# A change to a kernel

A Trainium2 kernel in Tile. Each change is traced through the code before it is run; then its result is given, and at the end why.

## The inputs

From the reference program:

~~~python
D_MODEL = 1024
BATCH = 1
SEQ = 256
DEPTH = 2
HEAD_DIM = 64
ROPE_THETA = 10000.0
RMS_EPS = 1e-6
QBLK = 128
NEG_INF = -1e30
GRID_W = 64
NA_HEADS = 8
NA_ROWS = 8
NA_COLS = 16
NA_WIDTH = NA_HEADS * HEAD_DIM
MLA_HEADS = 8
MLA_Q_RANK = 256
MLA_KV_RANK = 128
MLA_NOPE = 64
MLA_ROPE = 32
MLA_V = 64
DIL_PAIRS = ((128, 1), (512, 4), (2048, 16))
DIL_GROUPS = len(DIL_PAIRS)
DIL_HEADS = D_MODEL // HEAD_DIM
D_FF = 4 * D_MODEL
N_EVEN = (DEPTH + 1) // 2
N_ODD = DEPTH // 2
EVEN_IN = 3 * NA_WIDTH + MLA_Q_RANK + MLA_KV_RANK + MLA_ROPE
EVEN_MIX = NA_WIDTH + MLA_HEADS * MLA_V
ODD_IN = DIL_GROUPS * 3 * DIL_HEADS * HEAD_DIM
ODD_MIX = DIL_HEADS * HEAD_DIM
kernel_name = "hybrid_na_mla_dilated_encoder"
_drawn_inputs = setup_inputs
def setup_inputs(seed: int = 0) -> dict:
    key = jax.random.key(seed)
    ks = jax.random.split(key, 16)
    f32 = jnp.float32
    def nrm(k, shape, scale):
        return jax.random.normal(k, shape, f32) * scale
    return {
        "x": nrm(ks[0], (BATCH, SEQ, D_MODEL), 1.0),
        "norm_mix": 1.0 + nrm(ks[1], (DEPTH, D_MODEL), 0.1),
        "norm_mlp": 1.0 + nrm(ks[2], (DEPTH, D_MODEL), 0.1),
        "norm_final": 1.0 + nrm(ks[3], (D_MODEL,), 0.1),
        "ev_w_in": nrm(ks[4], (N_EVEN, D_MODEL, EVEN_IN), D_MODEL ** -0.5),
        "ev_rpb": nrm(ks[5], (N_EVEN, NA_HEADS, 2 * NA_ROWS - 1, 2 * NA_COLS - 1), 0.5),
        "ev_q_norm": 1.0 + nrm(ks[6], (N_EVEN, MLA_Q_RANK), 0.1),
        "ev_w_uq": nrm(ks[7], (N_EVEN, MLA_Q_RANK, MLA_HEADS * (MLA_NOPE + MLA_ROPE)), MLA_Q_RANK ** -0.5),
        "ev_kv_norm": 1.0 + nrm(ks[8], (N_EVEN, MLA_KV_RANK), 0.1),
        "ev_w_ukv": nrm(ks[9], (N_EVEN, MLA_KV_RANK, MLA_HEADS * (MLA_NOPE + MLA_V)), MLA_KV_RANK ** -0.5),
        "ev_w_o": nrm(ks[10], (N_EVEN, EVEN_MIX, D_MODEL), EVEN_MIX ** -0.5),
        "od_w_in": nrm(ks[11], (N_ODD, D_MODEL, ODD_IN), D_MODEL ** -0.5),
        "od_w_o": nrm(ks[12], (N_ODD, ODD_MIX, D_MODEL), ODD_MIX ** -0.5),
        "mlp_w1": nrm(ks[13], (DEPTH, D_MODEL, D_FF), D_MODEL ** -0.5),
        "mlp_w2": nrm(ks[14], (DEPTH, D_FF, D_MODEL), D_FF ** -0.5),
    }
def setup_inputs(seed=0):
    import zlib
    import numpy as np
    out = dict(_drawn_inputs(seed))
    spreads = {}
    factors = {'ev_q_norm': 5.2, 'ev_kv_norm': 3.392}
    for name, (base, spread) in spreads.items():
        noise = np.random.default_rng([zlib.crc32(name.encode()), seed]).standard_normal(out[name].shape)
        drawn = base * np.exp(spread * noise) if base else spread * noise
        out[name] = __import__('jax').numpy.asarray(drawn.astype(out[name].dtype))
    for name, factor in factors.items():
        out[name] = (out[name] * factor).astype(out[name].dtype)
    return out
~~~

## The kernel

This version passes the check below. Parts that the changes do not touch are left out, as marked.

~~~python
from contextlib import ExitStack
import numpy as np
import concourse.bass as bass
import concourse.tile as tile
from concourse import mybir
from concourse.masks import make_identity
from concourse._compat import with_exitstack
F32 = mybir.dt.float32
F32R = mybir.dt.float32r
AF = mybir.ActivationFunctionType
ALU = mybir.AluOpType
ENG = mybir.EngineType
PSUM = bass.MemoryType.PSUM
P = 128
D = 1024
KT = D // P
T = 256
NT = T // P
HD = 64
GRID_W = 64
NEG = -1e30
EPS = 1e-6
CV = 416 + 512
MLA_SCALE = (64 + 32) ** -0.5
WCH = 2048
WBUFS = 3
RAWBUFS = 4
BLK = 512
LOAD_AHEAD = 4
SPLIT_AHEAD = 2
WPARTS = 4
NORM_PRIO = 300
@with_exitstack
def trunk(ctx, tc, a, out):
    nc = tc.nc
    const = ctx.enter_context(tc.tile_pool(name="const", bufs=1))
    act = ctx.enter_context(tc.tile_pool(name="act", bufs=1))
    work = ctx.enter_context(tc.tile_pool(name="work", bufs=2))
    wraw = ctx.enter_context(tc.tile_pool(name="wraw", bufs=RAWBUFS))
    wsp = ctx.enter_context(tc.tile_pool(name="wsp", bufs=WBUFS))
    ps = ctx.enter_context(tc.tile_pool(name="ps", bufs=4, space=PSUM))
    def scratch(shape, name):
        n = int(np.prod(shape))
        v = work.tile([P, 512], F32, tag="scratch", name=name, bufs=12)[:, :n]
        if len(shape) == 2:
            v = v.rearrange("p (a b) -> p a b", b=shape[1])
        return v
    def half_tile(pool, name, bufs, tag="half"):
        return pool.tile([P, KT, T], F32R, tag=tag, name=name, bufs=bufs)
    def quarter_pair(name):
        return [act.tile([P, KT // 2, T], F32R, tag="quarter", name=name + v, bufs=4) for v in "hl"]
    def bank(tag):
        return ps.tile([P, 512], F32, tag=tag, name=tag)
    x = act.tile([P, KT, T], F32, name="x")
    warm = const.tile([P, 512], mybir.dt.bfloat16, name="warm")
    nc.vector.memset(warm, 0.0)
    idle = bank("acc")
    def keep_warm(n):
        for _ in range(n):
            nc.tensor.matmul(idle, warm[:, 0:P], warm, start=True, stop=True)
    keep_warm(8)
    gains = const.tile([P, 4 * KT], F32, name="gains")
    nc.scalar.dma_start(gains, a["gains"])
    ident = const.tile([P, P], F32, name="ident")
    make_identity(nc, ident)
    mhalf = const.tile([P, 1], F32, name="mhalf")
    nc.gpsimd.memset(mhalf, -0.5)
    table = const.tile([P, 1], F32, name="table")
    nc.scalar.activation(table, mhalf, AF.Copy)
    mean = const.tile([P, P], F32, name="mean")
    nc.gpsimd.memset(mean, 1.0 / D)
    specs = []
    def plan(name, n):
        for j in range(a[name].shape[0]):
            specs.append((a[name][j], n, WPARTS, False))
    def plan_mlp(layer):
        up = [(a["w1"][layer, j], WCH, 2, False) for j in range(16)]
        down = [(a["w2"][layer, j], WCH, 2, j < 14) for j in range(16)]
        specs.extend(up[:3])
        for j in range(13):
            specs.extend((down[j], up[j + 3]))
        specs.extend(down[13:])
# ... lines 83 to 96 left out
    def load_weight(pieces=1, before=lambda i: None):
        j = state["loaded"]
        src, n, _, seven = specs[j]
        if seven:
            blocks = src.rearrange("p (b n) -> p b n", n=BLK)
            sums = state["pool"].tile([P, 2, BLK], F32, tag="sum", name="sum", bufs=3)
# ... lines 103 to 106 left out
        raw = wraw.tile([P, WCH], F32, tag="raw", name="raw")
# ... lines 108 to 112 left out
        state["loaded"] = j + 1
    def cut(j, i, n):
        w = specs[j][1] // n
        return slice(i * w, (i + 1) * w)
    def split_piece(eng=None):
# ... lines 118 to 120 left out
        if i == 0:
            parts[j][1:3] = (wsp.tile([P, WCH], F32R, tag=v, name=v) for v in ("whi", "wlo"))
# ... lines 123 to 130 left out
    def more_sums(part):
        raw, sums = part[0].rearrange("p (b n) -> p b n", n=BLK), part[3]
        every = state["pool"].tile([P, BLK], F32, tag="every", name="every", bufs=1)
        nc.vector.tensor_tensor(raw[:, 3, :], sums[:, 1, :], raw[:, 0, :], op=ALU.add)
        nc.vector.tensor_tensor(every, raw[:, 3, :], raw[:, 1, :], op=ALU.add)
        part.append(every)
    def split_sums(part):
        _, hi, lo, sums, every = part
        more = [state["pool"].tile([P, 3, BLK], F32R, tag=v, name=v, bufs=2) for v in ("sumh", "suml")]
        split(*(t[:, 0:2, :] for t in more), sums)
        split(*(t[:, 2, :] for t in more), every)
        return [[z[:, b * BLK:(b + 1) * BLK] for b in range(4)] + [t[:, b, :] for b in range(3)] for z, t in zip((hi, lo), more)]
    def prefetch(loads, splits):
        while state["loaded"] < min(loads, len(specs)):
            load_weight()
        while state["split"] < (min(splits, len(specs)), 0):
            split_piece()
    def weight():
        j = state["used"]
        prefetch(j + 1, j + 1)
        prefetch(j + LOAD_AHEAD, j + SPLIT_AHEAD)
        state["used"] = j + 1
        return parts.pop(j)[1:3]
    def split(hi, lo, src, eng=None):
        a = nc.scalar.copy(hi, src).ins
        return a, (eng or nc.vector).tensor_tensor(lo, src, hi.bitcast(F32), op=ALU.subtract).ins
    def mm3(o, sh, sl, mh, ml, first, last):
        nc.tensor.matmul(o, sh, mh, start=first, stop=False)
        nc.tensor.matmul(o, sh, ml, start=False, stop=False)
        nc.tensor.matmul(o, sl, mh, start=False, stop=last)
    def two_heads(o, hi, lo, ts):
        for n, (y, z) in enumerate(((hi, hi), (hi, lo), (lo, hi))):
            for j in range(2):
                pb = slice(64 * j, 64 * j + 64)
                nc.tensor.matmul(o[j], y[pb, 0, ts], z[pb, 1, :], start=n == 0, stop=n == 2)
    def weave(main, side, lead=0):
        done = 0
        for i, step in enumerate(main):
            step()
            while done < len(side) and done * (len(main) - lead) < (i + 1 - lead) * len(side):
                side[done]()
                done += 1
    def tok(t):
        return slice(t * P, (t + 1) * P)
    def rsqrt(ss, tag):
        r = work.tile([P, 1], F32, tag="rstd" + tag, name="rstd")
        nc.gpsimd.tensor_tensor(r, ss, mhalf, op=ALU.pow)
        return r
    def two(z):
        return z.rearrange("p (f n) -> p f n", f=2)
    def prepare(k, n, xT, ts=slice(0, T)):
        v, hi, lo, gk = x[:, k, ts], xT[0][:, k, ts], xT[1][:, k, ts], gains[:, n * KT + k:n * KT + k + 1]
        return (lambda: nc.scalar.activation(hi, v, AF.Copy, scale=gk).ins,
                lambda: nc.vector.scalar_tensor_tensor(lo, v, gk, hi.bitcast(F32), ALU.mult, ALU.subtract).ins)
    def add_squares(b, s):
        q = scratch([2, T], "q") if b else two(s)
        nc.scalar.activation(q, x[:, 2 * b:2 * b + 2, :], AF.Square)
        if b:
            nc.vector.tensor_tensor(two(s), two(s), q, op=ALU.add)
        if b == 3:
            return nc.vector.tensor_tensor(s[:, 0:T], s[:, 0:T], s[:, T:2 * T], op=ALU.add).ins
    def columns(s):
        pr = bank("w")
        for t in range(NT):
            nc.tensor.matmul(pr[:, t:t + 1], s[:, tok(t)], mean[:, 0:1], start=True, stop=True)
        ms = work.tile([P, NT], F32, tag="ms", name="ms")
        nc.vector.tensor_scalar(ms, pr[:, 0:NT], EPS, None, ALU.add)
        return ms
    def rstd(s):
        r = work.tile([P, NT], F32, tag="rstd", name="rstd")
        nc.gpsimd.tensor_tensor(r, columns(s), mhalf.broadcast_to([P, NT]), op=ALU.pow)
        return r
    def inverse_columns(s):
        inv = columns(s)
        nc.vector.reciprocal(inv, inv)
        return inv
    def diagonal(r, t):
        dg = work.tile([P, P], F32, tag="diag", name="diag")
        nc.vector.tensor_scalar(dg, ident, r[:, t:t + 1], float(D), ALU.mult, ALU.mult)
        return dg
    def as_row(dg):
        pr = bank("w")
        for t in range(NT):
            nc.tensor.matmul(pr[:, tok(t)], mean, dg[t], start=True, stop=True)
        return pr[:, 0:T]
    def column(r, t):
        return r[:, t:t + 1]
    def sum_tile():
        return work.tile([P, 2 * T], F32, tag="squares", name="squares", bufs=1)
    def run_all(steps):
        for s in steps:
            s()
# ... lines 223 to 235 left out
    def open_accs():
        return [bank("acc") for _ in range(4)]
    def onto(accs, w, c, v, m, first, last, fbs):
        for fb in fbs:
            cs = slice(c + fb * P, c + fb * P + P)
            o = accs[fb // 2][:, (fb % 2) * T:(fb % 2) * T + T]
            mm3(o, w[0][:, cs], w[1][:, cs], m[0][v], m[1][v], first and fb % 2 == 0, last and fb % 2 == 1)
    ALL = slice(None)
    def out_steps(accs, mixed, wo, k):
        def step(fbs):
            if k // 2 not in wo:
                wo[k // 2] = weight()
            onto(accs, wo[k // 2], (k % 2) * D, (ALL, k % 4), mixed[k // 4], k == 0, k == KT - 1, fbs)
        return [lambda fbs=fbs: step(fbs) for fbs in (range(0, 4), range(4, 8))]
    def out_last(accs, mixed, wo):
        def step(b):
            for k in (6, 7):
                if 3 not in wo:
                    wo[3] = weight()
                onto(accs, wo[3], (k % 2) * D, (ALL, k % 4), mixed[k // 4], False, k == KT - 1, (2 * b, 2 * b + 1))
        return [lambda b=b: step(b) for b in range(4)]
    SEVEN = (("P1", 5, 0), ("P2", 4, 1), ("Q3", 0, 2), ("Q6", 1, 3), ("Q5", 3, 4), ("Q7", 2, 5), ("Q4", 6, 6))
    EIGHT = {"P2": ((1, 0), (0, 1)), "Q3": ((1, 3), (0, 2)), "C22": ((3, 3), (2, 2)), "Q4": ((3, 0), (2, 1))}
    def mlp(mp, xT, s, apart=(), beside=lambda j, p: None):
        hs = {}
        quarters = [act.tile([P, KT // 2, T], F32R, tag="quarter", name="hh", bufs=4) for _ in range(3)]
        def up(j, pu):
# ... lines 263 to 272 left out
            h = mp.tile([P, 8, P], F32, tag="h", name="h", bufs=1)
            nc.scalar.activation(h[:, 4:8, :].rearrange("p (t f) n -> p f t n", f=2), r.rearrange("p (f t n) -> p f t n", f=2, t=2), AF.Square)
            hh = quarters[j % 3].rearrange("p a (b n) -> p (a b) n", n=P)
            hl = mp.tile([P, 7, P], F32R, tag="hl", name="hl", bufs=3)
# ... lines 277 to 284 left out
        def down(j, m):
            wh, wl = weight()
            hh, hl = hs[j]
            first = j == 0
            for n, i, b in SEVEN:
                end = j == 13 and (n not in EIGHT or n in apart)
                mm3(m[n], hh[:, i, :], hl[:, i, :], wh[b], wl[b], first, end)
                if n == "Q3":
                    beside(j, m["C22"])
# ... lines 294 to 301 left out
        tail = {j: weight() for j in (14, 15)}
        def last(n, o=None, c=slice(0, BLK)):
            o = m[n] if o is None else o
            new = n == "C22" or n in apart
            for j, w in tail.items():
                for i, (at, b) in enumerate(EIGHT[n]):
                    wh, wl = (z[:, b * BLK + c.start:b * BLK + c.stop] for z in w)
                    mm3(o, hs[j][0][:, at, :], hs[j][1][:, at, :], wh, wl, new and (j, i) == (14, 0), (j, i) == (15, 1))
        return m, last, inv
    def onto_tokens(o, m, scale, v, op=ALU.add):
        nc.vector.scalar_tensor_tensor(o, m, scale, v, ALU.mult, op)
    def mlp_between(mp, xT, s):
        state["pool"] = mp
        return mlp(mp, xT, s)
    def turn_over(m, last, inv, n):
# ... lines 317 to 319 left out
        y = {}
        def turn(t, h, pt):
            with tc.high_priority(NORM_PRIO):
                for k in range(4):
                    nc.tensor.transpose(pt[:, k * P:(k + 1) * P], y[t, h][:, k * P:(k + 1) * P], ident)
                v = x[:, 4 * h:4 * h + 4, tok(t)]
                nc.vector.tensor_tensor(v, pt.rearrange("p (k n) -> p k n", k=4), v, op=ALU.add)
                for k in range(4 * h, 4 * h + 4):
                    done = [step() for step in prepare(k, n, xT, tok(t))]
            if (t, h) == (1, 0):
                with tc.issue_after(done[0]), tc.issue_after(done[1]):
                    for b in range(4):
                        add_squares(b, s)
        def step(o, name, scale, v, op=ALU.add):
            with tc.high_priority(NORM_PRIO):
                onto_tokens(o, m[name], scale, v, op)
            return o
        sc = lambda: scratch([512], "y")
        last("P2")
        p0, p1 = sc(), sc()
        nc.scalar.activation(p0, m["P1"], AF.Copy, scale=i0)
        nc.scalar.activation(p1, m["P1"], AF.Copy, scale=i1)
        y[0, 0] = step(sc(), "P2", i0, p0)
        v0 = step(sc(), "Q6", i0, p0, ALU.subtract)
# ... lines 344 to 356 left out
    def finish(mp, xT, s):
        state["pool"] = mp
        HALF = [slice(0, 512), slice(512, D)]
        xt = []
        v = {}
        def tokens_first(j, pt):
            if j % 2 == 0 and 2 <= j < 10:
                t, h = divmod(j // 2 - 1, 2)
                if not xt:
                    spare = act.tile([P, KT // 2, T], F32R, tag="quarter", name="xt0", bufs=4)
                    xt.extend((spare.bitcast(F32).rearrange("p k n -> p (k n)"), mp.tile([P, D], F32, name="xt1")))
                v[t, h] = xt[t][:, HALF[h]]
                for k in range(4):
                    nc.tensor.transpose(pt[:, k * P:(k + 1) * P], x[:, 4 * h + k, tok(t)], ident)
                nc.scalar.copy(v[t, h], pt)
        m, last, inv = mlp(mp, xT, s, ("Q4",), tokens_first)
        i0, i1 = (column(inv, t) for t in range(NT))
        g = [scratch([512], "gain") for _ in HALF]
        for h, cs in enumerate(HALF):
            nc.sync.dma_start(g[h], a["norm_final"][cs].partition_broadcast(P))
        def square_sum(z, o):
            nc.scalar.activation(scratch([z.shape[-1]], "junk"), z, AF.Square, scale=D ** -0.5, accum_out=o)
        last("P2")
        p0, w1 = scratch([512], "p0"), scratch([512], "w1")
        nc.scalar.activation(p0, m["P1"], AF.Copy, scale=i0)
        nc.scalar.activation(w1, m["P1"], AF.Copy, scale=i1)
        for o, op in (((0, 0), ALU.add), ((0, 1), ALU.subtract)):
            nc.vector.tensor_tensor(v[o], v[o], p0, op=op)
        onto_tokens(v[0, 0], m["P2"], i0, v[0, 0])
# ... lines 386 to 389 left out
        ss = work.tile([P, 4], F32, tag="ssf", name="ss")
        for h in range(2):
            square_sum(v[0, h], ss[:, h:h + 1])
        onto_tokens(w1, m["Q6"], i1, w1, ALU.subtract)
        onto_tokens(w1, m["Q7"], i1, w1)
        nc.vector.tensor_tensor(v[1, 1], v[1, 1], w1, op=ALU.add)
        onto_tokens(v[1, 1], m["Q5"], i1, v[1, 1])
        nc.vector.tensor_tensor(v[1, 0], v[1, 0], w1, op=ALU.subtract)
        onto_tokens(v[1, 0], m["Q4"], i1, v[1, 0])
        last("C22")
        nc.vector.tensor_scalar(ss[:, 2:3], ss[:, 0:1], ss[:, 1:2], EPS, ALU.add, ALU.add)
        r = rsqrt(ss[:, 2:3], "x")
        for h, cs in enumerate(HALF):
            y = scratch([512], "y")
            nc.vector.scalar_tensor_tensor(y, v[0, h], r, g[h], ALU.mult, ALU.mult)
            nc.sync.dma_start(out[0:P, cs], y)
        ss = work.tile([P, 4], F32, tag="ssf", name="ss")
        xg = [scratch([512], "xg") for _ in range(2)]
        onto_tokens(v[1, 1], m["C22"], i1, v[1, 1])
        square_sum(v[1, 1], ss[:, 0:1])
        nc.vector.tensor_tensor(xg[1], v[1, 1], g[1], op=ALU.mult)
        for i, c in enumerate((slice(0, 256), slice(256, 512))):
            o = bank("w")[:, 0:256]
            last("Q4", o, c)
            z = v[1, 0][:, c]
            onto_tokens(z, o, i1, z)
            if i == 0:
                square_sum(z, ss[:, 1:2])
            else:
                nc.vector.tensor_scalar(ss[:, 2:3], ss[:, 0:1], ss[:, 1:2], EPS, ALU.add, ALU.add)
                nc.vector.tensor_tensor_reduce(out=scratch([256], "junk"), in0=z, in1=z, op0=ALU.mult, op1=ALU.add,
                                               scale=1.0 / D, scalar=ss[:, 2:3], accum_out=ss[:, 3:4])
            nc.vector.tensor_tensor(xg[0][:, c], z, g[0][:, c], op=ALU.mult)
        r = rsqrt(ss[:, 3:4], "x")
        nc.vector.tensor_scalar(xg[1], xg[1], r, None, ALU.mult)
        nc.sync.dma_start(out[P:T, HALF[1]], xg[1])
        nc.scalar.activation(xg[0], xg[0], AF.Copy, scale=r)
        nc.scalar.dma_start(out[P:T, HALF[0]], xg[0])
    def even(ep):
        xT = xh, xl = half_tile(act, "xh", 2), half_tile(act, "xl", 2)
        def load_x(k, n):
            nc.sync.dma_start(x[:, k:k + n, :], a["x"][:, k:k + n, :])
        load_weight(4, lambda i: load_x(i // 2, 1) if i % 2 == 0 else None)
        load_weight(2, lambda i: load_x(2 + i, 1))
        load_x(4, 4)
        for _ in range(3):
            load_weight(2)
        both = ep.tile([P, 2, T], F32, name="both")
        cosr = ep.tile([P, NT, 32], F32, name="cosr")
        sinr = ep.tile([P, NT, 32], F32, name="sinr")
        gc = ep.tile([P, 384], F32, name="gc")
        def small_loads():
            nc.sync.dma_start(cosr, a["cos_r"])
            nc.sync.dma_start(sinr, a["sin_r"])
            nc.sync.dma_start(gc[:, 0:256], a["q_norm"].partition_broadcast(P))
            nc.sync.dma_start(gc[:, 256:384], a["kv_norm"].partition_broadcast(P))
        def rope(dst, src, n, cos, sin, half):
            w = 2 * half
            t1, t2 = scratch([n, w], "r1"), scratch([n, w], "r2")
            nc.vector.tensor_tensor(t1, src, cos.unsqueeze(1).broadcast_to([P, n, w]), op=ALU.mult)
            for lo, hi in ((0, half), (half, w)):
                nc.vector.tensor_tensor(t2[:, :, lo:hi], src[:, :, half - lo:half - lo + half],
                                        sin[:, lo:hi].unsqueeze(1).broadcast_to([P, n, half]), op=ALU.mult)
            nc.vector.tensor_tensor(dst, t1, t2, op=ALU.add)
        cT_h, cT_l = quarter_pair("c")
        kpe = ep.tile([P, NT, 32], F32, name="kpe")
        vna = ep.tile([P, NT, 512], F32, name="vna")
        def first_products(o, k, c0, n):
            w = held[k // 2]
            ws = slice((k % 2) * CV + c0, (k % 2) * CV + c0 + n)
            for t in range(NT):
                mm3(o[t][:, 0:n], xh[:, k, tok(t)], xl[:, k, tok(t)], w[0][:, ws], w[1][:, ws], k == 0, k == KT - 1)
        CQ = ((0, 256), (256, 384))
        def c_squares(t):
            for i, (c0, c1) in enumerate(CQ):
                nc.scalar.activation(scratch([c1 - c0], "junk"), pc[t][:, c0:c1], AF.Square, accum_out=cs[:, i, t:t + 1])
        def c_norms():
            rr, rc = (work.tile([P, n], F32, tag=tg, name=tg, bufs=1) for tg, n in (("crr", NT), ("crc", 2 * NT)))
            rc = rc.rearrange("p (i t) -> p i t", i=2)
            nc.vector.tensor_tensor(rr, r, r, op=ALU.mult)
            for i, (c0, c1) in enumerate(CQ):
                nc.vector.scalar_tensor_tensor(cs[:, i, :], cs[:, i, :], 1.0 / (c1 - c0), rr, ALU.mult, ALU.mult)
            nc.vector.tensor_scalar(cs, cs, EPS, None, ALU.add)
            nc.gpsimd.tensor_tensor(rc, cs, mhalf.unsqueeze(1).broadcast_to([P, 2, NT]), op=ALU.pow)
            nc.vector.tensor_tensor(rc, rc, r.unsqueeze(1).broadcast_to([P, 2, NT]), op=ALU.mult)
            steps = []
            for t in range(NT):
                cn = scratch([384], "cn")
                for i, (c0, c1) in enumerate(CQ):
                    nc.vector.scalar_tensor_tensor(cn[:, c0:c1], pc[t][:, c0:c1], rc[:, i, t:t + 1], gc[:, c0:c1], ALU.mult, ALU.mult)
                kp = scratch([32], "kp")
                nc.vector.tensor_scalar(kp, pc[t][:, 384:416], column(r, t), None, ALU.mult)
                rope(kpe[:, t, :].unsqueeze(1), kp.unsqueeze(1), 1, cosr[:, t, :], sinr[:, t, :], 16)
                def step(t=t, cn=cn):
                    pt = bank("w")
                    for k in range(3):
                        nc.tensor.transpose(pt[:, k * P:(k + 1) * P], cn[:, k * P:(k + 1) * P], ident)
                    split(cT_h[:, 0:3, tok(t)], cT_l[:, 0:3, tok(t)], pt[:, 0:384].rearrange("p (k n) -> p k n", k=3))
                steps.append(step)
            return steps
        held = {}
        pc, pv = [bank("acc") for _ in range(NT)], [bank("acc") for _ in range(NT)]
        cs = work.tile([P, 2 * NT], F32, tag="cs", name="cs", bufs=1).rearrange("p (i t) -> p i t", i=2)
        s = sum_tile()
        def feature(k):
            run_all(prepare(k, 0, xT))
        def weights(k):
            for _ in range(WPARTS // 2):
                done = split_piece()
            held[k // 2] = parts[k // 2][1:]
            return done
# ... lines 501 to 527 left out
        with tc.issue_after(ins[0]), tc.issue_after(ins[1]):
# ... lines 529 to 531 left out
            for t in range(NT):
                nc.scalar.activation(vna[:, t, :], pv[t], AF.Copy, scale=column(r, t))
        qk = {}
        def qk_steps(c):
            hold = {}
            def step(f, half):
                if not hold:
                    hold["w"], hold["p"] = weight(), bank("acc" if c else "w")
                (wh, wl), pq = hold["w"], hold["p"]
                for k in range(4 * half, 4 * half + 4):
                    ws = slice(k * 256 + f * P, k * 256 + f * P + P)
                    mm3(pq[:, f * T:(f + 1) * T], wh[:, ws], wl[:, ws], xh[:, k, :], xl[:, k, :], k == 0, k == KT - 1)
                if f == 1 and half == 1:
                    th, tl = (ep.tile([P, 2, T], F32R, tag=n, name=n, bufs=2) for n in ("qk_h", "qk_l"))
                    q32 = scratch([2, T], "q32")
                    nc.vector.tensor_tensor(q32, pq.rearrange("p (f n) -> p f n", f=2), both, op=ALU.mult)
                    split(th, tl, q32)
                    qk[c] = th, tl
            return [lambda f=f, h=h: step(f, h) for f in range(2) for h in range(2)]
        vml = ep.tile([P, NT, 512], F32, name="vml")
        mT = {}
        def heads_transposed(n, t, h, src):
            pt = bank("w")
            for i in range(4):
                nc.tensor.transpose(pt[0:96, i * P:(i + 1) * P], src[:, i, :], ident)
            hs = slice(4 * h, 4 * h + 4)
            split(mT[n][0][0:96, hs, tok(t)], mT[n][1][0:96, hs, tok(t)], pt[0:96].rearrange("p (i n) -> p i n", i=4))
        def uq_steps():
            hold, src = {}, {}
            def gemm(t, h):
                if not hold:
                    hold["w"] = weight()
                    mT["q"] = half_tile(ep, "qh", 2, "mq"), half_tile(ep, "ql", 2, "mq")
                wh, wl = hold["w"]
                pq = bank("acc")
                for k in range(2):
                    ws = slice(k * 768 + h * 384, k * 768 + h * 384 + 384)
                    mm3(pq[:, 0:384], cT_h[:, k, tok(t)], cT_l[:, k, tok(t)], wh[:, ws], wl[:, ws], k == 0, k == 1)
                pq4 = pq[:, 0:384].rearrange("p (h d) -> p h d", d=96)
                s = src[t, h] = scratch([4, 96], "qtok")
                nc.scalar.copy(s[:, :, 0:64], pq4[:, :, 0:64])
                rope(s[:, :, 64:96], pq4[:, :, 64:96], 4, cosr[:, t, :], sinr[:, t, :], 16)
            def turn(t, h):
                heads_transposed("q", t, h, src.pop((t, h)))
            th = [(t, h) for t in range(NT) for h in range(2)]
            return [lambda v=v: gemm(*v) for v in th], [lambda v=v: turn(*v) for v in th]
        def ukv_steps():
            hold, src = {}, {}
            def gemm(t, h):
                if not hold:
                    hold["w"] = weight()
                    mT["k"] = half_tile(ep, "kh", 2, "mk"), half_tile(ep, "kl", 2, "mk")
                wh, wl = hold["w"]
                pk = bank("acc")
                ws = slice(h * 512, h * 512 + 512)
                mm3(pk, cT_h[:, 2, tok(t)], cT_l[:, 2, tok(t)], wh[:, ws], wl[:, ws], True, True)
                pk4 = pk.rearrange("p (h d) -> p h d", d=128)
                s = src[t, h] = scratch([4, 96], "ktok")
                nc.scalar.copy(s[:, :, 0:64], pk4[:, :, 0:64])
                nc.gpsimd.tensor_copy(s[:, :, 64:96], kpe[:, t, :].unsqueeze(1).broadcast_to([P, 4, 32]))
                nc.vector.tensor_copy(vml[:, t, h * 256:(h + 1) * 256].rearrange("p (h d) -> p h d", d=64), pk4[:, :, 64:128])
            def turn(t, h):
                heads_transposed("k", t, h, src.pop((t, h)))
# ... lines 595 to 599 left out
        def load_bias(n):
            if n < 8:
                _, t, hp = items[n]
                biases[n] = ep.tile([P, 2, T], F32, tag="bias", name="bias", bufs=2)
                nc.sync.dma_start(biases[n], a["rpb"][t, hp])
        def scores(n):
            kind, t, hp = items[n]
            load_bias(n + 2)
            sb = [bank("w")[:, 0:T] for _ in range(2)] if kind == 0 else bank("w").rearrange("p (j n) -> p j n", j=2)
            s_of = lambda j: sb[j] if kind == 0 else sb[:, j]
            if kind == 0:
                two_heads(sb, *qk[hp], tok(t))
            else:
                for j in range(2):
                    h = 2 * hp + j
                    (qh, ql), (kh, kl) = mT["q"], mT["k"]
                    mm3(sb[:, j], qh[0:96, h, tok(t)], ql[0:96, h, tok(t)], kh[0:96, h, :], kl[0:96, h, :], True, True)
            pp, sn = scratch([2, T], "pp"), scratch([2, T], "sn")
            mn, z, rz = (work.tile([P, 2], F32, tag=v, name=v, bufs=3) for v in ("mn", "z", "rz"))
            for j in range(2):
                o = s_of(j)
                if kind == 0:
                    nc.vector.tensor_tensor_reduce(out=sn[:, j], in0=o, in1=biases[n][:, j, :], op0=ALU.add, op1=ALU.min,
                                                   scale=-1.0, scalar=3e38, accum_out=mn[:, j:j + 1])
                else:
                    nc.vector.tensor_scalar(sn[:, j], o, -MLA_SCALE, None, ALU.mult, ALU.min, accum_out=mn[:, j:j + 1])
            for j in range(2):
                nc.scalar.activation(pp[:, j], sn[:, j], AF.Exp, bias=mn[:, j:j + 1], scale=-1.0, accum_out=z[:, j:j + 1])
            nc.vector.reciprocal(rz, z)
            for j in range(2):
                nc.scalar.activation(pp[:, j], pp[:, j], AF.Copy, scale=rz[:, j:j + 1])
            probs[n] = pp
        def turn_probs(n):
            pp = probs.pop(n)
            pt = bank("w")
            for b in range(4):
                nc.tensor.transpose(pt[:, b * P:(b + 1) * P], pp[:, b // 2, (b % 2) * P:(b % 2 + 1) * P], ident)
            turned[n] = scratch([4, P], "pts")
            nc.any.tensor_copy(out=turned[n], in_=pt.rearrange("p (b n) -> p b n", b=4))
        def mix(n):
            kind, t, hp = items[n]
# ... lines 641 to 643 left out
            v = (vna, vml)[kind]
            pvo = bank("acc" if n < 6 else "w")
            for kk in range(NT):
                for j in range(2):
                    h = 2 * hp + j
                    nc.tensor.matmul(pvo[64 * j:64 * j + 64, 0:P], v[:, kk, h * 64:(h + 1) * 64], pts[:, 2 * j + kk, :],
                                     start=kk == 0, stop=kk == NT - 1)
            split(*(z[:, hp, tok(t)] for z in mixed[kind]), pvo[:, 0:P])
        def attention():
            out = []
            for n in range(len(items) + 2):
                for fn, m in ((scores, n), (turn_probs, n - 1), (mix, n - 2)):
                    if 0 <= m < len(items):
                        out.append(lambda fn=fn, m=m: fn(m))
                if n == 0:
                    out += [lambda: None] * 2
            return out
# ... lines 661 to 666 left out
        row = as_row(dg)
        nc.scalar.mul(both[:, 0, :], row, HD ** -0.5)
        nc.scalar.copy(both[:, 1, :], row)
        run_all(first[3:])
        turn_c[0]()
        accs, wo = [], {}
        main = [(1.31, f) for c in range(1, 4) for f in qk_steps(c)]
        main.insert(1, (0, turn_c[1]))
        i = lambda t, h: 2 * t + h
        for h in range(2):
            main += [(.65, kg[i(0, h)]), (.98, ug[i(0, h)]), (.43, kt[i(0, h)]), (.65, kg[i(1, h)]), (.43, ut[i(0, h)]),
                     (.98, ug[i(1, h)]), (.43, kt[i(1, h)]), (.43, ut[i(1, h)])]
        main += [(0, lambda: accs.extend(open_accs()))]
        main += [(1.3, f) for k in range(6) for f in out_steps(accs, mixed, wo, k)]
        side = attention()
        at = -5
        total = sum(c for c, _ in main) + at
        done = 0
        for c, f in main:
            f()
            at += c
            while done < len(side) and done * total < at * len(side):
                side[done]()
                done += 1
        return accs, out_last(accs, mixed, wo)
    def odd(op, xT, s, late):
        xh, xl = xT
        cosT = op.tile([P, T], F32, name="cosT")
        sinT = op.tile([P, T], F32, name="sinT")
        mask = op.tile([P, NT, 384], F32, name="mask")
        for dst, nm in ((cosT, "cos_f"), (sinT, "sin_f"), (mask, "dil_mask")):
            nc.sync.dma_start(dst, a[nm])
        mixed = [quarter_pair("oa"), quarter_pair("ob")]
        k12 = []
        for i in range(2):
            z = op.tile([P, 2, 4, P], F32, name=f"k12_{i}")
            nc.gpsimd.memset(z, 0.0)
            k12.append(z)
        def unit_tiles(u):
            d = {"k12": k12[u % 2]}
            for n, shape, dt in (("q0h", [P, 2, T], F32R), ("q0l", [P, 2, T], F32R), ("q12", [P, 2, T], F32),
                                 ("v0", [P, NT, P], F32), ("v12", [P, 4, P], F32)):
                d[n] = op.tile(shape, dt, tag=n, name=n, bufs=2)
            return d
        def value_steps(d):
            wt, acc = [], {}
            def gemm(i, half):
                if len(wt) <= half:
                    wt.append(weight())
                first = i not in acc
                if first:
                    acc[i] = bank("acc")
                pq = acc[i]
                wh, wl = wt[half]
                for k in range(4):
                    ws = slice(k * 384, k * 384 + 384)
                    kk = 4 * half + k
                    mm3(pq[:, 0:384], xh[:, kk, tok(i)], xl[:, kk, tok(i)], wh[:, ws], wl[:, ws], first and k == 0, not first and k == 3)
            def out(i):
                pq, ri = acc[i], column(r[0], i)
                nc.vector.tensor_scalar(d["v0"][:, i, :], pq[:, 0:P], ri, None, ALU.mult)
                for c in range(2):
                    rows = slice(64 * c, 64 * c + 64)
                    nc.scalar.activation(d["v12"][0:64, 2 * i + c, :], pq[rows, P:2 * P], AF.Copy, scale=ri[rows])
                    nc.scalar.activation(d["v12"][64:P, 2 * i + c, :], pq[rows, 2 * P:3 * P], AF.Copy, scale=ri[rows])
            return [lambda i=i, h=h: gemm(i, h) for i in range(NT) for h in range(2)], [lambda i=i: out(i) for i in range(NT)]
        def qk_steps(d):
            hold = {}
            def gemm(b, f, half):
                if f == 0 and half == 0:
                    hold["w"], hold["p"] = weight(), bank("acc")
                (wh, wl), pq = hold["w"], hold["p"]
                for k in range(4 * half, 4 * half + 4):
                    ws = slice((f * KT + k) * P, (f * KT + k + 1) * P)
                    mm3(pq[:, f * T:(f + 1) * T], wh[:, ws], wl[:, ws], xh[:, k, :], xl[:, k, :], k == 0, k == KT - 1)
                if f == 1 and half == 1:
                    rope(b, pq)
            def rope(b, pq):
                sw, r1 = scratch([512], "sw"), scratch([2, T], "r1")
                for r in range(0, P, 64):
                    nc.scalar.copy(sw[r:r + 32], pq[r + 32:r + 64])
                    nc.scalar.copy(sw[r + 32:r + 64], pq[r:r + 32])
                sw = sw.rearrange("p (f n) -> p f n", f=2)
                nc.vector.tensor_tensor(r1, pq.rearrange("p (f n) -> p f n", f=2), cosT.unsqueeze(1).broadcast_to([P, 2, T]), op=ALU.mult)
                nc.vector.tensor_tensor(sw, sw, sinT.unsqueeze(1).broadcast_to([P, 2, T]), op=ALU.mult)
                if b == 0:
                    nc.vector.tensor_tensor(r1, r1, sw, op=ALU.add)
                    split(d["q0h"], d["q0l"], r1)
                elif b == 1:
                    nc.vector.tensor_tensor(d["q12"], r1, sw, op=ALU.add)
                else:
                    for r in (0, 64):
                        cut = lambda z: z[r:r + 64].rearrange("p j (c n) -> p j c n", n=64)
                        nc.vector.tensor_tensor(d["k12"][r:r + 64, :, :, r:r + 64], cut(r1), cut(sw), op=ALU.add)
            return [lambda v=(b, f, h): gemm(*v) for b in range(3) for f in range(2) for h in range(2)]
        def all_values(d):
            g, o = value_steps(d)
            return [g[0], lambda: run_all([g[1], o[0]]), g[2], lambda: run_all([g[3], o[1]])]
        turned = {}
        def attention(u, d, other, pause=2):
            probs = {}
            def scores():
                ss = {(i, j): bank("w") for i in range(NT) for j in range(2)}
                for i in range(NT):
                    two_heads([ss[i, j][:, 0:T] for j in range(2)], d["q0h"], d["q0l"], tok(i))
                for i in range(NT):
                    for j in range(2):
                        for c in range(2):
                            rows = slice(64 * c, 64 * c + 64)
                            nc.tensor.matmul(ss[i, j][rows, T:T + P], d["q12"][:, j, i * P + 64 * c:i * P + 64 * c + 64],
                                             d["k12"][:, j, 2 * i + c, :], start=True, stop=True)
                other()
                for i in range(NT):
                    for j in range(2):
                        sn, pp = scratch([384], "sn"), scratch([384], "pp")
                        mn, z, rz = (work.tile([P, 1], F32, tag=v, name=v, bufs=4) for v in ("dmn", "dz", "drz"))
                        nc.vector.tensor_tensor_reduce(out=sn, in0=ss[i, j][:, 0:384], in1=mask[:, i, :], op0=ALU.add, op1=ALU.min,
                                                       scale=-(HD ** -0.5), scalar=3e38, accum_out=mn)
                        nc.scalar.activation(pp, sn, AF.Exp, bias=mn, scale=-1.0, accum_out=z)
                        nc.vector.reciprocal(rz, z)
                        nc.scalar.activation(pp, pp, AF.Copy, scale=rz)
                        probs[i, j] = pp
            def turn(i, j):
                pp = probs.pop((i, j))
                pt = bank("w")
                for b in range(3):
                    nc.tensor.transpose(pt[:, b * P:(b + 1) * P], pp[:, b * P:(b + 1) * P], ident)
                pts = turned[u, i, j] = op.tile([P, 3, P], F32, tag="pts", name="pts", bufs=6)
                nc.any.tensor_copy(out=pts, in_=pt[:, 0:384].rearrange("p (b n) -> p b n", b=3))
            wait = lambda: None
            return [scores] + [wait] * pause + [f for i in range(NT) for j in range(2) for f in (lambda i=i, j=j: turn(i, j), wait)]
        def mix(u, d, out_tag):
            pvo = bank(out_tag)
            for i in range(NT):
                pts = [turned.pop((u, i, j)) for j in range(2)]
                at = i * P
                for kk in range(NT):
                    for j in range(2):
                        cs = slice(64 * j, 64 * j + 64)
                        nc.tensor.matmul(pvo[cs, tok(i)], d["v0"][:, kk, cs], pts[j][:, kk, :], start=kk == 0, stop=False)
                for c in range(2):
                    qs = slice(64 * c, 64 * c + 64)
                    for j in range(2):
                        cs = slice(64 * j, 64 * j + 64)
                        nc.tensor.matmul(pvo[cs, at + 64 * c:at + 64 * c + 64], d["v12"][:, 2 * i + c, cs], pts[j][:, 2, qs],
                                         start=False, stop=c == 1)
            split(*(z[:, u % 4, :] for z in mixed[u // 4]), pvo[:, 0:T])
        d, nd = unit_tiles(0), unit_tiles(1)
        v0, v_out = value_steps(d)
        run_all([late[0], v0[0], late[1], v0[1], v0[3], v0[2]])
        r = [rstd(s)]
        dg = [diagonal(r[0], t) for t in range(NT)]
        run_all(v_out)
        first = qk_steps(d)
        run_all(first[:2])
        row = as_row(dg)
# ... lines 823 to 826 left out
        for u in range(2, 8):
            pd, d, nd = d, nd, unit_tiles(u)
            side = attention(u - 1, d, lambda: mix(u - 2, pd, "acc"))
            weave(qk_steps(nd) + all_values(nd), side + [lambda: mix(6, d, "acc")] if u == 7 else side)
        accs, wo = open_accs(), {}
        side = attention(7, nd, lambda: None) + [lambda: mix(7, nd, "w")]
        weave([f for k in range(6) for f in out_steps(accs, mixed, wo, k)], side)
        return accs, out_last(accs, mixed, wo)
    def phase(name, fn, *args):
        with tc.tile_pool(name=name, bufs=1, reuse_waits="tile") as pool:
            return fn(pool, *args)
# ... lines 838 to 840 left out
    accs, last = phase("odd", odd, xT, s, late)
    xT, s = hand_over(accs, last, 3)
    phase("mlp1", finish, xT, s)
def _tables(dim, order):
    inv = (np.float32(1.0) / (np.float32(10000.0) ** (np.arange(0, dim, 2, dtype=np.float32) / np.float32(dim)))).astype(np.float32)
    ang = (order.astype(np.float32)[:, None] * inv[None, :]).astype(np.float64)
    c, s = np.cos(ang).astype(np.float32), np.sin(ang).astype(np.float32)
    c, s = np.concatenate([c, c], 1), np.concatenate([-s, s], 1)
    lay = lambda z: np.ascontiguousarray(z.reshape(NT, P, dim).transpose(1, 0, 2))
    return lay(c), lay(s)
def _order():
    nat = np.arange(T)
    order = np.empty(T, np.int64)
    order[64 * (nat % 4) + 16 * ((nat // 4) % 4) + nat // 16] = nat
    return order
ORDER = _order()
def _constants():
    con = {}
    con["cos_r"], con["sin_r"] = _tables(32, ORDER)
    con["cos_f"], con["sin_f"] = (np.ascontiguousarray(np.tile(z.transpose(1, 0, 2).reshape(T, HD).T, (2, 1)))
                                  for z in _tables(HD, ORDER))
    q = ORDER.reshape(NT, P)
    own = ORDER.reshape(4, 64).repeat(64, axis=0).reshape(NT, P, 64)
    ok0 = np.abs(q[:, :, None] - ORDER[None, None, :]) <= 64
    d = q[:, :, None] - own
    ok1 = (d % 4 == 0) & (np.abs(d) <= 256)
    ok2 = (d % 16 == 0) & (np.abs(d) <= 1024)
    m = np.where(np.concatenate([ok0, ok1, ok2], 2), 0.0, NEG).astype(np.float32)
    con["dil_mask"] = np.ascontiguousarray(m.transpose(1, 0, 2))
    return con
def _layout(i):
    f = np.ascontiguousarray
    w = i["ev_w_in"][0]
    d = {"x": f(i["x"][0][ORDER].T.reshape(KT, P, T).transpose(1, 0, 2))}
    d["w_cv"] = f(np.concatenate([w[:, 1536:], w[:, 1024:1536]], 1).reshape(4, 2, P, CV).transpose(0, 2, 1, 3).reshape(4, P, -1))
    d["w_qk"] = f(w[:, :1024].reshape(KT, P, 2, 4, P).transpose(3, 1, 0, 2, 4).reshape(4, P, -1))
    d["w_uq"] = f(i["ev_w_uq"][0].reshape(1, 2, P, 768).transpose(0, 2, 1, 3).reshape(1, P, -1))
    d["w_ukv"] = f(i["ev_w_ukv"][0].reshape(1, P, 1024))
    d["w_oe"] = f(i["ev_w_o"][0].reshape(4, 2, P, D).transpose(0, 2, 1, 3).reshape(4, P, -1))
    d["w_oo"] = f(i["od_w_o"][0].reshape(4, 2, P, D).transpose(0, 2, 1, 3).reshape(4, P, -1))
    wo = i["od_w_in"][0].reshape(D, 3, 3, 8, 2, HD)
    cols = [(0, 0, 0), (0, 0, 1), (0, 1, 0), (0, 1, 1), (1, 0, 0), (2, 0, 0),
            (1, 0, 1), (2, 0, 1), (1, 1, 0), (2, 1, 0), (1, 1, 1), (2, 1, 1)]
    qk = np.stack([wo[:, g, s, :, j] for g, s, j in cols], 2).reshape(KT, P, 8, 3, 2, P)
    d["w_oqk"] = f(qk.transpose(2, 3, 1, 4, 0, 5).reshape(8, 3, P, WCH))
    d["w_ov"] = f(wo[:, :, 2].reshape(2, 4, P, 3, 8, P).transpose(4, 0, 2, 1, 3, 5).reshape(8, 2, P, 4 * 384))
    d["w1"] = f(i["mlp_w1"].reshape(2, KT, P, 16, 256).transpose(0, 3, 2, 1, 4).reshape(2, 16, P, WCH))
    w2 = i["mlp_w2"].reshape(2, 16, 2, P, 2, BLK).transpose(0, 1, 3, 2, 4, 5).reshape(2, 16, P, 4, BLK)
    d["w2"] = f(w2[:, :, :, [0, 2, 3, 1]].reshape(2, 16, P, WCH))
    r, c = np.arange(T) // GRID_W, np.arange(T) % GRID_W
    start = np.clip(c - 8, 0, GRID_W - 16)
    inside = (c[None, :] >= start[:, None]) & (c[None, :] < start[:, None] + 16)
    at_q, at_k = np.nonzero(inside)
    rp = np.full((8, T, T), NEG, np.float32)
    rp[:, at_q, at_k] = i["ev_rpb"][0][:, r[at_k] - r[at_q] + 7, c[at_k] - c[at_q] + 15]
    rp = rp[:, ORDER][:, :, ORDER]
    d["rpb"] = f(rp.reshape(4, 2, NT, P, T).transpose(2, 0, 3, 1, 4))
    d["q_norm"], d["kv_norm"] = f(i["ev_q_norm"][0]), f(i["ev_kv_norm"][0])
    d["norm_final"] = f(i["norm_final"])
    gains = np.stack([i["norm_mix"], i["norm_mlp"]], 1).reshape(4 * KT, P)
    d["gains"] = f(gains.T)
    return d
def kernel(**inputs):
    import concourse.bacc as bacc
    from concourse.bass_utils import run_bass_kernel_spmd as run
    arrays = _layout({k: np.asarray(v) for k, v in inputs.items()})
    arrays.update(_constants())
    nc = bacc.Bacc("TRN2", target_bir_lowering=False, num_devices=1)
    aps, given = {}, {}
    for name, v in arrays.items():
        given["in_" + name] = v
        aps[name] = nc.dram_tensor("in_" + name, v.shape, mybir.dt.from_np(v.dtype), kind="ExternalInput").ap()
    out = nc.dram_tensor("out", (T, D), F32, kind="ExternalOutput").ap()
    with tile.TileContext(nc) as tc:
        trunk(tc, aps, out)
    r = run(nc, [given], core_ids=[0])
    y = np.empty((1, T, D), np.float32)
    y[0, ORDER] = r.results[0]["out"]
    return y
~~~

## The check

Each version is built for the chip and then run in the instruction-level simulator with its race detector on. The run must end, and the outputs must be finite and agree with the reference within bounds. A version can fail by a data race, a semaphore race, a deadlock, NaN or inf, wrong values, a read of memory that it has not written, or a refusal by the build. The simulator fills memory that was never written with NaN and refuses most reads of bytes that still belong to an earlier tile. Tile gives a tile its slot at its first write; tiles of one tag take their slots in the order in which the code first writes them, while other ready work may be reordered; a deadlock over slots is found when the kernel is built. The race detector takes semaphore waits and drains, with what follows from them, as order. Queue order serves between TensorE's matmuls and transposes, except in the row-tile case below; on another engine it does not order a compute instruction's write after an earlier compute instruction's read, whatever the distance. It also counts as data races, when nothing orders them, two engines on one PSUM bank and 32-partition quadrant, reads included; two matmuls from different row tiles of one tiling mode into one bank and quadrant; and two Pool instructions in which different Q7 cores both read or both write the same 16 partitions, the cores being counted from each operand's start partition. A wait on an engine's compute instruction covers its earlier compute instructions. Most reads of SBUF or PSUM bytes last written under another tensor's name are refused, padding included.

## Change 1, to the kernel above

~~~diff
--- before.py
+++ after.py
@@ -697,14 +697,9 @@
         for dst, nm in ((cosT, "cos_f"), (sinT, "sin_f"), (mask, "dil_mask")):
             nc.sync.dma_start(dst, a[nm])
         mixed = [quarter_pair("oa"), quarter_pair("ob")]
-        k12 = []
-        for i in range(2):
-            z = op.tile([P, 2, 4, P], F32, name=f"k12_{i}")
-            nc.gpsimd.memset(z, 0.0)
-            k12.append(z)
         def unit_tiles(u):
-            d = {"k12": k12[u % 2]}
-            for n, shape, dt in (("q0h", [P, 2, T], F32R), ("q0l", [P, 2, T], F32R), ("q12", [P, 2, T], F32),
+            d = {}
+            for n, shape, dt in (("q0h", [P, 2, T], F32R), ("q0l", [P, 2, T], F32R), ("q12", [P, 2, T], F32), ("k12", [P, 2, T], F32),
                                  ("v0", [P, NT, P], F32), ("v12", [P, 4, P], F32)):
                 d[n] = op.tile(shape, dt, tag=n, name=n, bufs=2)
             return d
@@ -752,12 +747,8 @@
                 if b == 0:
                     nc.vector.tensor_tensor(r1, r1, sw, op=ALU.add)
                     split(d["q0h"], d["q0l"], r1)
-                elif b == 1:
-                    nc.vector.tensor_tensor(d["q12"], r1, sw, op=ALU.add)
                 else:
-                    for r in (0, 64):
-                        cut = lambda z: z[r:r + 64].rearrange("p j (c n) -> p j c n", n=64)
-                        nc.vector.tensor_tensor(d["k12"][r:r + 64, :, :, r:r + 64], cut(r1), cut(sw), op=ALU.add)
+                    nc.vector.tensor_tensor(d["q12" if b == 1 else "k12"], r1, sw, op=ALU.add)
             return [lambda v=(b, f, h): gemm(*v) for b in range(3) for f in range(2) for h in range(2)]
         def all_values(d):
             g, o = value_steps(d)
@@ -770,11 +761,13 @@
                 for i in range(NT):
                     two_heads([ss[i, j][:, 0:T] for j in range(2)], d["q0h"], d["q0l"], tok(i))
                 for i in range(NT):
-                    for j in range(2):
+                    for n in range(2):
                         for c in range(2):
-                            rows = slice(64 * c, 64 * c + 64)
-                            nc.tensor.matmul(ss[i, j][rows, T:T + P], d["q12"][:, j, i * P + 64 * c:i * P + 64 * c + 64],
-                                             d["k12"][:, j, 2 * i + c, :], start=True, stop=True)
+                            ts = slice(i * P + 64 * c, i * P + 64 * c + 64)
+                            for g in range(2):
+                                j, pb, at = g ^ n, slice(64 * g, 64 * g + 64), T + 64 * g
+                                nc.tensor.matmul(ss[i, j][64 * c:64 * c + 64, at:at + 64], d["q12"][pb, j, ts], d["k12"][pb, j, ts],
+                                                 start=True, stop=True)
                 other()
                 for i in range(NT):
                     for j in range(2):
~~~

### Trace

1. The diff, hunk by hunk.
- Hunk 1: removes the two persistent tiles `k12_0`, `k12_1` ([P, 2, 4, P], zeroed by `nc.gpsimd.memset`) and adds tag "k12", [P, 2, T] F32, `bufs=2`, to `unit_tiles`.
- Hunk 2: the `b == 2` branch of `rope` writes the whole `d["k12"]` with one `tensor_tensor`, in place of two block writes on the diagonal.
- Hunk 3: the four K=128, M=64, N=128 matmuls per `i` into `ss[i, j][rows, T:T + P]` become eight K=64, M=64, N=64 matmuls, operands at partitions `pb` (0:64 or 64:128), output `ss[i, g ^ n][64c:64c+64, T+64g : T+64g+64]`; PSUM tag "w".

2. Hunk 1, space. Old: 2 tiles × 2·4·128·4 B = 8 KiB per partition. New: 2 slots × 2·256·4 B = 4 KiB. The pool shrinks by 4 KiB.

3. Hunk 1, slots. Does the tag "k12" rotate without a cycle? `unit_tiles(u)` is called once per unit; `k12` is written in `rope(2, pq)` of `qk_steps(nd)` and read in `scores` of `attention(u, d, ...)`. In trip u the writes go to unit u while unit u-1 is read; unit u needs the slot of unit u-2, whose only reader, `scores` of attention(u-2), was traced in the previous trip. That is the lifetime of "q12", written at `b == 1` and read by the same matmul. Two slots suffice. Lines 823 to 826, which handle units 0 and 1, are left out. The removed memsets carried Tile's edges on the removed tiles; no other tile hung on them.

4. Hunk 2, written bytes. `nc.vector.tensor_tensor(d["k12"], r1, sw, op=ALU.add)` has three [P, 2, T] operands starting at partition 0, so all 128 × 512 elements are written under the tile's name. The reads `d["k12"][pb, j, ts]` lie inside it: largest `ts` is i=1, c=1, 192:256. No zero fill is read any more.

5. Hunk 3, values. From `cols`, block b=1, f=j holds `(1,0,j)` on partitions 0:64 and `(2,0,j)` on 64:128; block b=2 holds the keys `(1,1,j)`, `(2,1,j)` likewise. Old: `k12[r:r+64, j, 2i+c, r:r+64]` = keys of tokens 64(2i+c).. of the group on rows r; with zeros off the diagonal, output columns T:T+64 took group 1 and T+64:T+128 group 2. New: g=0 contracts partitions 0:64 into column `at` = 256, g=1 contracts 64:128 into `at` = 320, with `ts` = 128i+64c = 64(2i+c). Same products, same columns, matching `ok1`, `ok2` in `dil_mask`. For each (i, c), n and g give (j, g) = (0,0), (1,1), (1,0), (0,1): all four blocks, so `ss[i, j][:, 0:384]` is fully written. Every matmul has `start=True, stop=True`; the Trainium skill, PSUM — Partial Sum Buffer, states that the first flag clears bits and not data, and the `two_heads` group in columns 0:256 is closed before (`stop=n == 2`). Values agree.

6. Hunk 3, operand legality. lhsT [64, 64] and rhs [64, 64] both start at partition 64g; output starts at partition 64c, 64 fp32 columns inside one bank. All starts are 0 or 64, so tile position (64g, 64c) is legal. Both inputs are F32 in SBUF.

7. Hunk 3, row tiles and banks. Call the banks B00, B01, B10, B11 for `ss[i, j]`. Row tile is R0 for g=0, R1 for g=1. Issue order for i=0:
- m1: n=0, c=0, g=0: B00, partitions 0:64, R0, columns 256:320.
- m2: n=0, c=0, g=1: B01, 0:64, R1, 320:384.
- m3: n=0, c=1, g=0: B00, 64:128, R0.
- m4: n=0, c=1, g=1: B01, 64:128, R1.
- m5: n=1, c=0, g=0: B01, 0:64, R0, 256:320.
- m6: n=1, c=0, g=1: B00, 0:64, R1, 320:384.
- m7: n=1, c=1, g=0: B01, 64:128, R0.
- m8: n=1, c=1, g=1: B00, 64:128, R1.
i=1 repeats this on B10 and B11, and so does every unit 0 to 7.
Within one n, `g ^ n` keeps neighbouring matmuls on different banks. Across n it does not separate them: m1 (R0) and m6 (R1) both write B00, quadrants 0 and 1; m2 (R1) and m5 (R0) both write B01, quadrants 0 and 1; m3/m8 and m4/m7 do the same in quadrants 2 and 3. All eight are 64×64 tiles, one tiling mode. The columns differ, but the unit of conflict is bank × quadrant.

8. What orders m2 before m5? The Trainium skill, PSUM — Partial Sum Buffer, quotes that different row tiles cannot access one bank at the same time and that software must synchronise them. Tile gives two TensorE instructions queue order only, and the detector does not accept queue order across row tiles; it takes semaphore waits and drains. Could a wait intervene? The inputs of m5, `q12[0:64, 1, ts]` and `k12[0:64, 1, ts]`, come from the same two Vector instructions that m1 already waited on, so no new wait is needed. The bank B01 was acquired at the `two_heads` write. No other engine reads `ss` until after `other()`. The pair writes disjoint columns of one tile, and no line between them drains TensorE or waits on m2. Other ready matmuls from `qk_steps(nd)` may be woven in, yet their waits concern the weight split and "acc" banks, and nothing makes those follow from m2's completion on each of the 64 pairs (4 pairs × 2 values of i × 8 units). The pairs stand unordered.

9. Against `two_heads`. There `o[j]` is written from row tile j only, one bank per row tile, with M=128. The new m6 writes B00 from R1 after the R0 writes of `two_heads`; those are 64×128 tiles, another tiling mode, outside the stated rule. This adds nothing to step 8. The old matmuls contracted all 128 partitions and had no row tile to differ in.

10. Remaining neighbours. The PSUM allocation is unchanged: four "w" banks per `scores`, `other()` on "acc". The Vector reads of `ss[i, j][:, 0:384]` wait on the matmuls through Tile, which comes after the conflicting pairs and orders none of them against each other.

11. Weighing. Space, slots, written bytes, operand rules and values close in steps 2 to 6. The one fault is in steps 7 and 8: two matmuls of one tiling mode from row tiles 0 and 64 write one bank and quadrant with only queue order between them. It arises in the first `scores` of the odd layer, before any output, on every unit. The build is expected to succeed, and the race detector is expected to report the pair, m2/m5 or m1/m6 first.

Verdict before the run: it fails with a data race (chance of passing: 14 in 100).

### Result

The version failed with a data race.

~~~text
PsumBankConflict: PSUM bank conflict (core 0): PE WRITE(w_3890) and the earlier PE WRITE(w_3890) both use PSUM bank 6, partitions 0-31, and nothing orders them: the earlier instruction is PE instruction #2184 and engine PE is only synchronized with PE instructions through #2122. PSUM collision: two Tensor Engine matmuls from different row tiles (stationary operands at SBUF partitions 64 and 0, tiling mode 64x64) write the same PSUM bank quadrant (partitions 0-63 and 0-63) without ordering. The PE array runs different row tiles of one tiling mode concurrently; on trn2 this is NRT error 1004 (PSUM_COLLISION) at 4 or more fp32 columns per matmul and silently wrong sums at 1-2 columns.
Prior Instruction I-3906 :  PE Matmult out=[dt.float32@w_3890_set+320:[[512, 64], [1, 64]]] in=[dt.float32@k12_3459_set+33024:[[512, 64], [1, 64]], dt.float32@q12_3458_set+33024:[[512, 64], [1, 64]]] start_tensor_calc=True stop_tensor_calc=True tile_size=(64, 64) tile_position=(64, 0) 
Current Instruction I-3909 :  PE Matmult out=[dt.float32@w_3890_set+256:[[512, 64], [1, 64]]] in=[dt.float32@k12_3459_set+256:[[512, 64], [1, 64]], dt.float32@q12_3458_set+256:[[512, 64], [1, 64]]] start_tensor_calc=True stop_tensor_calc=True tile_size=(64, 64) tile_position=(0, 0) 
~~~

## Trying a fix

Steps 7 and 8 found this. Prior I-3906 is m2 (row tile 64, `w_3890` column 320) and current I-3909 is m5 (row tile 0, column 256), both on bank 6, partitions 0-63. A repair needs one row tile per bank: head j on partitions 64j, as in `two_heads`.

~~~diff
--- before.py
+++ after.py
@@ -762,10 +762,10 @@
                     two_heads([ss[i, j][:, 0:T] for j in range(2)], d["q0h"], d["q0l"], tok(i))
                 for i in range(NT):
-                    for n in range(2):
+                    for g in range(2):
                         for c in range(2):
                             ts = slice(i * P + 64 * c, i * P + 64 * c + 64)
-                            for g in range(2):
-                                j, pb, at = g ^ n, slice(64 * g, 64 * g + 64), T + 64 * g
-                                nc.tensor.matmul(ss[i, j][64 * c:64 * c + 64, at:at + 64], d["q12"][pb, j, ts], d["k12"][pb, j, ts],
+                            for j in range(2):
+                                pb, at = slice(64 * j, 64 * j + 64), T + 64 * g
+                                nc.tensor.matmul(ss[i, j][64 * c:64 * c + 64, at:at + 64], d["q12"][pb, g, ts], d["k12"][pb, g, ts],
                                                  start=True, stop=True)
                 other()
@@ -873,6 +873,6 @@
     d["w_oo"] = f(i["od_w_o"][0].reshape(4, 2, P, D).transpose(0, 2, 1, 3).reshape(4, P, -1))
     wo = i["od_w_in"][0].reshape(D, 3, 3, 8, 2, HD)
-    cols = [(0, 0, 0), (0, 0, 1), (0, 1, 0), (0, 1, 1), (1, 0, 0), (2, 0, 0),
-            (1, 0, 1), (2, 0, 1), (1, 1, 0), (2, 1, 0), (1, 1, 1), (2, 1, 1)]
+    cols = [(0, 0, 0), (0, 0, 1), (0, 1, 0), (0, 1, 1), (1, 0, 0), (1, 0, 1),
+            (2, 0, 0), (2, 0, 1), (1, 1, 0), (1, 1, 1), (2, 1, 0), (2, 1, 1)]
     qk = np.stack([wo[:, g, s, :, j] for g, s, j in cols], 2).reshape(KT, P, 8, 3, 2, P)
     d["w_oqk"] = f(qk.transpose(2, 3, 1, 4, 0, 5).reshape(8, 3, P, WCH))
~~~

Reordered `cols` put group g+1, head j at partitions 64j and index g in both tiles, so `ss[i, j]` is written from row tile 64j alone, by `two_heads` too. The eight products and their columns stay, and `cosT` and `sinT` repeat every 64 rows. Space and instruction count do not change. The main risk is a left-out line that relies on the old packing; the printed lines show no other reader of `q12` or `k12`. Chance of passing: 91 in 100.

The patched version passed the check.

The run confirms that with both hunks together the check passes, values included; neither hunk was tested alone, and the patched version was not run on a chip. The patch cures the fault and keeps the compact `k12`, giving up only the old column order of `w_oqk`. "A repair needs one row tile per bank" is too strong: a wait or drain between the pairs would also order them.

## Why change 1 failed

The rule is in the Trainium skill, PSUM — Partial Sum Buffer: different row tiles cannot access one bank at the same time, and software must order them; disjoint columns do not help. Before the change, the replaced matmuls contracted all 128 partitions, so they had no row tile to differ in.

A chip is exposed too: the skill page reports error 1004 at 4 or more fp32 columns, and these matmuls write 64. This kernel on a chip: not run.

The trace in hindsight. The forecast was right. Steps 7 and 8 decided it, and they hold. The result settles the doubt left in step 11, "m2/m5 or m1/m6 first": m2/m5 is reported, since m5 is issued before m6. It also shows that no woven-in wait covered m2 and that the build accepted the operands. Step 3 for units 0 and 1, and step 11's "first `scores`", rested on left-out lines; the patched version's pass bears out the two slots of "k12" for all units, while the message does not name the unit, though the first is likely. Step 5's values were not run to the end in the packing that it describes; the patched version computes the same eight products per `i` in another packing, and its values agreed.

To carry over. When a change replaces a 128-partition contraction by matmuls over fewer partitions in different row tiles, list for every PSUM bank and quadrant which row tiles write it over the whole loop nest, not only between neighbouring matmuls. Two row tiles of one tiling mode on one bank and quadrant can collide even on disjoint columns, unless a wait that covers the earlier matmul, or a drain, lies between them.
